# A change to a kernel

A Trainium2 kernel in raw Bass. Each change is traced through the code before it is run; then its result is given, and at the end why.

## The inputs

From the reference program:

~~~python
D_MODEL = 1024
BATCH = 1
SEQ = 512
DEPTH = 1
Q_BLOCK = 128
EPS = 1e-6
MLA_HEADS = 8
MLA_Q_LORA = 384
MLA_KV_LORA = 256
MLA_NOPE = 128
MLA_ROPE = 64
MLA_V = 128
ROPE_BASE = 10000.0
DSA_HEADS = 8
DSA_HEAD_DIM = 128
IDX_HEADS = 8
IDX_DIM = 64
DSA_TOPK_MAX = 256
NSA_HEADS = 8
NSA_GROUPS = 2
NSA_HEAD_DIM = 128
CMP_STRIDE = 16
CMP_LEN = 2 * CMP_STRIDE
CMP_HIDDEN = 256
SEL_BLOCK = 64
SEL_COUNT = 16
WINDOW = 512
REL_BUCKETS = 32
REL_MAX_DIST = 128
REL_HEADS = DSA_HEADS + NSA_HEADS
MEM_LEN = 256
CROSS_HEADS = 4
CROSS_HEAD_DIM = D_MODEL // CROSS_HEADS
D_FF = 4 * D_MODEL
N_BRANCH = 3
BRANCH_WIDTH = D_MODEL
NORM_PRE_MIX, NORM_POST_MIX, NORM_PRE_CROSS, NORM_MEM, NORM_POST_CROSS, NORM_PRE_MLP, NORM_POST_MLP = 0, 1, 2, 3, 4, 5, 6
N_NORMS = 7
D_IN = sum(IN_WIDTHS)
kernel_name = 'hybrid_mla_dsa_nsa_gated_block'
_drawn_inputs = setup_inputs
def setup_inputs(seed: int = 0) -> dict:
    key = jax.random.key(seed)
    ks = jax.random.split(key, 20)
    f32 = jnp.float32
    def nrm(k, shape):
        return jax.random.normal(k, shape, f32)
    def w(k, shape, fan_in):
        return nrm(k, shape) * fan_in ** -0.5
    dk = NSA_HEAD_DIM
    return {
        'x': nrm(ks[0], (BATCH, SEQ, D_MODEL)),
        'mem': nrm(ks[1], (BATCH, MEM_LEN, D_MODEL)),
        'positions': jnp.tile(jnp.arange(SEQ, dtype=jnp.int32)[None, :], (BATCH, 1)),
        'rel_bias': 0.5 * nrm(ks[2], (REL_BUCKETS, REL_HEADS)),
        'norm_gains': 1.0 + 0.05 * nrm(ks[3], (DEPTH, N_NORMS, D_MODEL)),
        'w_in': w(ks[4], (DEPTH, D_MODEL, D_IN), D_MODEL),
        'mla_q_norm': 1.0 + 0.05 * nrm(ks[5], (DEPTH, MLA_Q_LORA)),
        'mla_kv_norm': 1.0 + 0.05 * nrm(ks[6], (DEPTH, MLA_KV_LORA)),
        'mla_w_uq': w(ks[7], (DEPTH, MLA_Q_LORA, MLA_HEADS * (MLA_NOPE + MLA_ROPE)), MLA_Q_LORA),
        'mla_w_ukv': w(ks[8], (DEPTH, MLA_KV_LORA, MLA_HEADS * (MLA_NOPE + MLA_V)), MLA_KV_LORA),
        'nsa_cmp_pos': 0.5 * nrm(ks[9], (DEPTH, 2, CMP_LEN, dk)),
        'nsa_cmp_w1': w(ks[10], (DEPTH, 2, CMP_LEN * dk, CMP_HIDDEN), CMP_LEN * dk),
        'nsa_cmp_w2': w(ks[11], (DEPTH, 2, CMP_HIDDEN, dk), CMP_HIDDEN),
        'w_branch': w(ks[12], (DEPTH, N_BRANCH, BRANCH_WIDTH, D_MODEL), BRANCH_WIDTH),
        'w_out': w(ks[13], (DEPTH, D_MODEL, D_MODEL), D_MODEL),
        'cross_wq': w(ks[14], (DEPTH, D_MODEL, D_MODEL), D_MODEL),
        'cross_wkv': w(ks[15], (DEPTH, D_MODEL, 2 * D_MODEL), D_MODEL),
        'cross_wo': w(ks[16], (DEPTH, D_MODEL, D_MODEL), D_MODEL),
        'mlp_w1': w(ks[17], (DEPTH, D_MODEL, D_FF), D_MODEL),
        'mlp_w2': w(ks[18], (DEPTH, D_FF, D_MODEL), D_FF),
    }
def setup_inputs(seed=0):
    import zlib
    import numpy as np
    out = dict(_drawn_inputs(seed))
    spreads = {}
    factors = {'mla_q_norm': 3.792, 'mla_kv_norm': 2.708}
    for name, (base, spread) in spreads.items():
        noise = np.random.default_rng([zlib.crc32(name.encode()), seed]).standard_normal(out[name].shape)
        drawn = base * np.exp(spread * noise) if base else spread * noise
        out[name] = __import__('jax').numpy.asarray(drawn.astype(out[name].dtype))
    for name, factor in factors.items():
        out[name] = (out[name] * factor).astype(out[name].dtype)
    return out
~~~

## The kernel

This version passes the check below. Parts that the changes do not touch are left out, as marked.

~~~python
from contextlib import ExitStack
import numpy as np
import concourse.bass as bass
import concourse.mybir as mybir
F32 = mybir.dt.float32
F32R = mybir.dt.float32r
I32 = mybir.dt.int32
ALU = mybir.AluOpType
ACT = mybir.ActivationFunctionType
AX = mybir.AxisListType.X
P = 128
T = 512
NT = T // P
D = 1024
KD = D // P
# ... lines 16 to 26 left out
SW = 256
GROUPS = D // SW
# ... lines 29 to 54 left out
def layer(nc, a, out):
# ... lines 56 to 58 left out
    def at(name, shape, kb, dt=F32):
        return nc.alloc_sbuf_tensor_at(name, shape, dt, offset=base + int(kb * KB))
    def sem(name):
        return ctx.enter_context(nc.semaphore(name))
    with ctx:
        raw = [at(f"raw{i}", [P, KD, SW], 8 * i) for i in range(2)]
        wh = [at(f"weight_high{i}", [P, KD, SW], 16 + 8 * i, F32R) for i in range(2)]
        wl = [at(f"weight_low{i}", [P, KD, SW], 32 + 8 * i, F32R) for i in range(2)]
# ... lines 67 to 70 left out
        merged = at("merged", [P, KD, T], 112)
# ... lines 72 to 117 left out
        mgH = at("merged_high", [P, KD, T], 140, F32R)
        mgL = at("merged_low", [P, KD, T], 156, F32R)
        yN = at("y_rows", [P, NT, D], 80)
        XN = at("residual_rows", [P, NT, D], 186)
        gainPost = [at("gain_post0", [P, D], 172), at("gain_post1", [P, D], 180), at("gain_post2", [P, D], 72)]
        gainPre = [at("gain_pre0", [P, D], 176), at("gain_pre1", [P, D], 172)]
# ... lines 124 to 129 stand in the diff
        heldL = [at("held_low0", [P, KD, SW], 104, F32R), at("held_low1", [P, KD, SW], 120, F32R)]
        kxT = at("cross_k", [P, KD, MEM], 112)
        vxN = at("cross_v", [P, 2, D], 120)
# ... lines 133 to 175 left out
        G = [ps("dense0", [P, 2, T]), ps("dense1", [P, 2, T])]
        SS = ps("score", [P, 2, T])
        S = [SS[:, 0, :], SS[:, 1, :]]
        W = ps("turned", [P, 2, T])
# ... lines 180 to 191 left out
        def wide(tile, k, c):
            return flat(tile)[:, 0:k * c].rearrange("p (k c) -> p k c", c=c)
# ... lines 194 to 196 left out
        def rows(name, *i):
            w = a[name][0]
            for j in i:
                w = w[j]
            return w.rearrange("(k p) c -> p k c", p=P)
        slabs, slab_at = [], {}
        def slab(name, pieces):
            slab_at[name] = len(slabs)
            slabs.append(pieces)
# ... lines 206 to 217 left out
        def merge_slabs(b, after=lambda name, n: None):
# ... lines 219 to 240 left out
        def compress_slabs(name, n):
            if n:
                nsa_slab("cw", compress_step(name, n))
            elif name == "bp":
                slab(("kc",), square_slab(win, C_KC, C_KC + SW))
                slab(("vc",), square_slab(win, C_VC, C_VC + SW))
        merge_slabs(1, compress_slabs)
        NSA_BEGIN = [("nq", 0), ("cw", (1, 2)), ("kk", 0), ("cw", (1, 3)), ("vv", 0)]
        for name, i in NSA_BEGIN:
            nsa_slab(name, i)
        for name, i in (("nq", 1), ("nq", 2), ("kk", 1), ("vv", 1), ("nq", 3)):
            nsa_slab(name, i)
# ... lines 253 to 261 stand in the diff
            for kk in range(2):
                row_slab(("cv", n, kk), rows("cross_wkv")[:, :, D:2 * D], n, kk)
        for n in range(GROUPS):
            slab(("cq", n), square_slab(rows("cross_wq"), n * SW, (n + 1) * SW))
        for kk in range(2):
            for n in range(2):
                row_slab(("co", n, kk), rows("cross_wo"), n, kk)
        FIRST_UP = len(slabs)
        SEGMENTS, FORMS = 4, 7
# ... lines 271 to 292 left out
        for g in range(SEGMENTS - 1):
            for i, place in enumerate((spareRaw[0], upRaw[0], spareRaw[0], spareRaw[2], upRaw[1], spareRaw[1], upRaw[1])):
                raw_place[slab_at["form", g, i]] = place
        for i, place in enumerate((*spareRaw, upRaw[0])):
# ... lines 297 to 308 stand in the diff
            step = KD // pieces_of[s]
            return [(dst[:, k:k + step, :], src[:, k:k + step, :]) for k in range(0, KD, step)]
        def split_pieces(s, dst, src):
            if s == slab_at["lat", 2]:
                return [(dst[:, :, 0:P + 32], src[:, :, 0:P + 32])]
            if s == slab_at["krik",]:
                return [(dst[:, :, 0:P], src[:, :, 0:P])]
# ... lines 316 to 323 left out
        product_at, takers, ready_at, used_at = {}, [], {}, {}
        events = [0]
        def part(s):
            events[0] += 1
            used_at[s] = events[0]
        def product(name, taker, s=None):
            product_at[name] = len(takers)
            takers.append(taker)
            part(s)
            ready_at[name] = events[0]
# ... lines 334 to 363 left out
        def merge_products(b, after=lambda name, n: None):
# ... lines 365 to 375 left out
        for name, i in NSA_BEGIN:
# ... lines 377 to 379 left out
            if name == "vv":
                product("hidT", "A")
            product((name, i), {"nq": "A", "kk": "V", "vv": "A"}[name], slab_at[name, i])
        product("cmp", "V")
# ... lines 384 to 398 stand in the diff
            part(slab_at["cv", n, 0])
            product(("cv", n), "A", slab_at["cv", n, 1])
        for n in range(GROUPS):
            product(("cq", n), "A", slab_at["cq", n])
# ... lines 403 to 430 left out
        place_free[slab_at["co", 0, 1]] = used_at[slab_at["cq", 2]]
        place_free[slab_at["co", 1, 1]] = ready_at["cq", 3]
        place_free[slab_at["up", 1]] = used_at[slab_at["co", 1, 0]]
        def row_bank(name, n, t):
            g = product_at[(*name, 0, 0)]
            return G[(g + (n if name == ("co",) else t // 2)) % 2][:, t % 2, :]
        def form_pair(g, i):
# ... lines 438 to 444 stand in the diff
        NSA_TILES = 4 * NT + 2
        def tile_order(unit):
            return range(NT - 1, -1, -1) if unit % 2 else range(NT)
# ... lines 448 to 465 left out
        product_ready = sem("product_ready")
        taken = {"A": sem("product_taken_by_act"), "V": sem("product_taken_by_dve")}
# ... lines 468 to 508 left out
        merged_ready = sem("merged_ready")
# ... lines 510 to 520 left out
        row_squared = [sem(f"row_squares{j}") for j in range(3)]
# ... lines 522 to 541 left out
        catt_high = sem("cross_attended_high")
        catt_taken = sem("cross_attended_taken")
        up_relu = sem("up_relu")
# ... lines 545 to 551 stand in the diff
        quarter_added = [sem(f"down_quarter_added{i}") for i in range(3)]
        form_copied = sem("form_products_copied")
        form_taken = sem("form_products_taken")
# ... lines 555 to 571 left out
        scratch = nc.dram_tensor("bias_scratch", (16, T + P), F32, kind="Internal").ap()
# ... lines 573 to 576 left out
        def _(sp):
            def load_rows(t):
                sp.dma_start(xN[:, t, :], out_row(a["x"])[:, t, :]).then_inc(s_x[t], 16)
            def load(s):
                if s >= 2:
                    sp.wait_ge(low_ready, split_at[s - 2])
                for src, view in slabs[s]:
                    sp.dma_start(view(raw[s % 2]), src).then_inc(loaded[s % 2], 16)
            first, second = half_pieces(0, raw[0], slabs[0][0][0])
            load_rows(0)
            sp.dma_start(*first).then_inc(s_first, 16)
            load_rows(1)
            sp.dma_start(*second).then_inc(loaded[0], 16)
            for t in range(2, NT):
                load_rows(t)
            sp.dma_start(gainRows[0:56, :], a["norm_gains"][0].rearrange("n (k p) -> (n k) p", p=P)).then_inc(s_setup, 16)
            sp.dma_start(gainRows[56:59, :], a["mla_q_norm"][0].rearrange("(k p) -> k p", p=P)).then_inc(s_setup, 16)
            sp.dma_start(gainRows[59:61, :], a["mla_kv_norm"][0].rearrange("(k p) -> k p", p=P)).then_inc(s_setup, 16)
            sp.dma_start(posRows[:, :], a["nsa_cmp_pos"][0].rearrange("n l d -> (n l) d")).then_inc(s_setup, 16)
            sp.dma_start(tab[:, :], a["rel_bias"]).then_inc(s_setup, 16)
            sp.dma_start(onehot[:, :], a["c_onehot"]).then_inc(s_setup, 16)
            load(1)
            sp.dma_start(turn, a["c_turn"]).then_inc(s_pos, 16)
            sp.dma_start(posI[:, :], a["positions"][0].partition_broadcast(P)).then_inc(s_pos, 16)
            sp.dma_start(strip0[:, :], a["c_strip"]).then_inc(s_strip0, 16)
            for s in range(2, slab_at["cw", 0, 0]):
                load(s)
            sp.wait_ge(attended_taken, 16)
            sp.dma_start(cmpW2[:, :, :, :].rearrange("p n k d -> p (n k) d"),
# ... lines 606 to 611 stand in the diff
            def load_up(u):
                sp.dma_start(upRaw[u % 2][:, :, :], slabs[slab_at["up", u]][0][0]).then_inc(up_loaded[u % 2], 16)
            def load_quarter(place, g, k, n, signal):
                sp.dma_start(wide(place, 4, T), quarter(g, k, n)).then_inc(signal, 16)
            def load_down(i, signal):
                sp.dma_start(wide(raw_place[slab_at["down", i // 2, i % 2]], 4, T),
                             slabs[slab_at["down", i // 2, i % 2]][0][0]).then_inc(signal, 16)
            for g in range(SEGMENTS):
# ... lines 620 to 633 left out
                else:
                    sp.wait_ge(low_ready, split_at[FIRST_UP - 2])
                    load_up(0)
                    sp.wait_ge(low_ready, split_at[FIRST_UP - 1])
# ... lines 638 to 642 left out
                    sp.wait_ge(hrow_ready[1], NT)
                    sp.dma_start(kept, XN[:, :, :]).then_inc(spilled, 16)
                    sp.wait_ge(spilled, 16)
# ... lines 646 to 665 left out
        def _(pe):
            def free(g):
                if g >= 2:
                    pe.wait_ge(taken[takers[g - 2]], taken_count[g - 2])
            def slab_half(s, half):
                pe.wait_ge(low_ready, split_at[s] - pieces_of[s] + 1 + half)
            def blocks3(out_ap, wide_pair, move_pair, first, last):
                (ah, al), (bh, bl) = wide_pair, move_pair
                pe.matmul(out_ap, ah, bh, start=first, stop=False)
                pe.matmul(out_ap, ah, bl, start=False, stop=False)
                return pe.matmul(out_ap, al, bh, start=False, stop=last)
# ... lines 677 to 770 left out
            def index_pair():
                for half in range(2):
                    n = index_next[0]
                    i, h = 1 + n // 8, n % 8
                    rows = slice(64 * half, 64 * half + 64)
# ... lines 776 to 832 left out
            lat = (latH, latL)
# ... lines 834 to 1027 left out
            def turn_memory(i):
                pe.wait_ge(mem_scaled, 2)
                if i:
                    pe.wait_ge(mem_taken, i)
                for c in range(4):
                    for t in range(2):
                        col = c % 2 * MEM + t * P
                        mm = pe.transpose(S[c // 2][:, col:col + P], memN[:, t, (4 * i + c) * P:(4 * i + c + 1) * P], ident[:, :])
                mm.then_inc(mem_turned, 1)
            def free_tile(name, n, t):
                g = product_at[(*name, n - 1, t)] if n else product_at[(*name, 0, 0)] - 2 + t // 2
                pe.wait_ge(taken[takers[g]], taken_count[g])
            def rows_tile(s, name, n, t, act, a0, first, last):
                high, low = wide(split_high(s), 4, T), wide(split_low(s), 4, T)
                c = slice(t * P, (t + 1) * P)
                if t == 0:
                    slab_half(s, 0)
                for k in range(4):
                    if t == 0 and k == 2 and s in halved:
                        slab_half(s, 1)
                    if name == ("co",) and t < 2:
                        pe.wait_ge(catt_taken, a0 + k + 1)
                    mm = blocks3(row_bank(name, n, t), (act[0][:, a0 + k, c], act[1][:, a0 + k, c]), (high[:, k, :], low[:, k, :]),
                                 first and k == 0, last and k == 3)
                return mm
            def turn_hidden_rows(j, t):
                pe.wait_ge(hrow_ready[j], t + 1)
                if t >= 2:
                    pe.wait_ge(hlow[j], t - 1)
# ... lines 1057 to 1090 stand in the diff
                free(g)
                for kk in range(2):
                    s = slab_at["cv", n, kk]
                    high, low = wide(wh[s % 2], 4, T), wide(wl[s % 2], 4, T)
                    slab_half(s, 0)
# ... lines 1096 to 1122 left out
            def cross_score(n, i):
                if i == 0:
                    pe.wait_ge(taken["A"], taken_count[product_at["cq", n]])
# ... lines 1126 to 1245 left out
        def _(act):
            roots = [0]
            def ready(name):
                act.wait_ge(product_ready, ready_at[name])
            def copy(dst, src, scale=1.0):
                return nc.scalar.activation(dst, src, ACT.Copy, scale=scale)
            def high(s):
                if s >= SLABS:
                    return
                act.wait_ge(*source_ready[s])
                if s >= 2:
                    act.wait_ge(product_ready, place_free[s])
                if s in halved:
                    for dst, src in half_pieces(s, split_high(s), raw_place[s]):
                        copy(dst, src).then_inc(high_ready, 1)
                    return
                for dst, src in split_pieces(s, split_high(s), raw_place[s]):
                    ins = copy(dst, src)
                ins.then_inc(high_ready, 1)
# ... lines 1265 to 1350 left out
            def turned_begin(heads, m):
                rows = [t for _, tiles in heads for t in tiles]
# ... lines 1353 to 1373 left out
            for p in range(4):
# ... lines 1375 to 1389 left out
                copy(kT[:, :, :], bank(("m3", p))[:, :, :]).then_inc(taken["A"], 1)
# ... lines 1391 to 1398 left out
                copy(vN[:, :, :], bank(("m4", p))[:, :, :].rearrange("p b (t c) -> p (b t) c", c=SW)).then_inc(taken["A"], 1)
# ... lines 1400 to 1403 left out
            def merge(b, tiles, first_tile):
                heads = [(8 * b + 6 + h, tiles) for h in range(2)]
                turned_begin(heads, first_tile)
                for n in range(GROUPS):
# ... lines 1408 to 1410 left out
                    if n or b:
                        last = product_at["bp", b, n - 1] if n else product_at["bp", b - 1, GROUPS - 1]
                        act.wait_ge(taken["V"], taken_count[last])
# ... lines 1414 to 1416 left out
                    if b == 1 and n:
                        high(slab_at["cw", *compress_step("bg", n)] + 2)
                    else:
# ... lines 1420 to 1425 stand in the diff
                        if n == 2:
                            compress_hidden(0)
                    elif b == 1:
                        compress_inputs()
            def compress_inputs():
                for kv, (name, dst) in enumerate((("kc", kcT), ("vc", vcT))):
                    ready(name)
                    copy(dst[:, :, :], bank(name)[:, :, :]).then_inc(taken["A"], 1)
# ... lines 1434 to 1436 left out
                    for r in range(2):
                        ins = copy(v[:, :, r * NC:(r + 1) * NC], flat_[:, r, :, :])
                    ins.then_inc(flat_high, 1)
            def compress_hidden(kv):
                ready(("hid", kv))
                copy(hidR[:, kv, :], S[kv][0:4 * NC, 0:SW]).then_inc(hid_taken, 1)
# ... lines 1443 to 1448 stand in the diff
                if p == 0:
                    act.wait_ge(taken["V"], taken_count[product_at["bp", 0, GROUPS - 1]])
                copy(qT[:, :, :], bank(("dq", p))[:, :, :], HEAD_SCALE).then_inc(taken["A"], 1)
# ... lines 1452 to 1461 left out
                copy(vN[:, :, :], bank(("dv", p))[:, :, :].rearrange("p b (t c) -> p (b t) c", c=SW)).then_inc(taken["A"], 1)
# ... lines 1463 to 1468 left out
            def nsa_query(p):
                ready(("nq", p))
                copy(qT[:, :, :], bank(("nq", p))[:, :, :], HEAD_SCALE).then_inc(taken["A"], 1)
            def nsa_value(r):
                ready(("vv", r))
                copy(vN[:, :, :], bank(("vv", r))[:, :, :].rearrange("p b (t c) -> p (b t) c", c=SW)).then_inc(taken["A"], 1)
# ... lines 1475 to 1511 left out
            def row_square(j, n, t, src):
                u = squares[j]
                squares[j] += 1
                if u >= 2:
                    act.wait_ge(row_squared[j], u - 1)
                nc.scalar.activation(squareJunk[:, u % 2 * T:(u % 2 + 1) * T], src, ACT.Square,
                                     accum_out=rowSquares[j][:, 4 * n + t:4 * n + t + 1]).then_inc(row_squared[j], 1)
            def projection_square(j, name, n, t):
                ready((*name, n, t))
                row_square(j, n, t, row_bank(name, n, t))
            def row_root(j, t):
                act.wait_ge(row_summed[j], t + 1)
                r = rowRoot[j][:, t:t + 1]
                nc.scalar.activation(r, r, ACT.Sqrt, bias=eps, scale=1.0 / D).then_inc(row_rooted[j], 1)
            def pre_root(j, t):
                act.wait_ge(row_squared[j], squares[j])
# ... lines 1528 to 1531 left out
                nc.scalar.activation(r, r, ACT.Sqrt, bias=eps, scale=1.0 / D).then_inc(pre_rooted[j], 1)
            def hidden_tile_high(j, t):
# ... lines 1534 to 1539 stand in the diff
                    act.wait_ge(memsum_ready, t)
                nc.scalar.activation(squareJunk[:, :], memN[:, t, :], ACT.Square,
                                     accum_out=stat[:, t:t + 1]).then_inc(memsum_ready, 1)
            act.wait_ge(memroot_ready, 1)
            root(nstat[:, 0:2])
            def mem_split(i):
                act.wait_ge(mem_turned, i + 1)
                for c in range(4):
# ... lines 1548 to 1564 stand in the diff
            pre_root(0, 1)
            pre_root(0, 2)
            high(slab_at["ck", 2] + 2)
# ... lines 1568 to 1570 left out
            for n in range(2):
# ... lines 1572 to 1575 left out
                copy(vxN[:, :, n * T:(n + 1) * T], bank(("cv", n))[:, :, :]).then_inc(taken["A"], 1)
# ... lines 1577 to 1580 left out
            def cross_turned(n):
                for j in range(2):
                    m = 2 * n + j
                    act.wait_ge(cturned_ready, m + 1)
                    copy(probXT[:, j, :], (PT, S[0])[j][:, :]).then_inc(cprobsT_ready, 1)
            def cross_heads(n):
                for b in range(2):
                    act.wait_ge(catt_ready, 2 * n + b + 1)
                    copy(coH[:, 2 * n + b, :], (OT, S[1])[b][:, :]).then_inc(catt_high, 1)
# ... lines 1590 to 1681 left out
        def _(dve):
            steps = [0]
            V = nc.vector
            def link(ins):
                steps[0] += 1
                ins.then_inc(dve_step, 1)
                dve.wait_ge(dve_step, steps[0])
            def ready(name):
                dve.wait_ge(product_ready, ready_at[name])
            def bank(name):
                return G[product_at[name] % 2]
            def low(s):
                if s >= SLABS:
                    return
                if s in halved:
                    halves = zip(half_pieces(s, split_low(s), raw_place[s]), half_pieces(s, split_high(s), raw_place[s]))
                    for n, ((dst, src), (hi, _)) in enumerate(halves):
                        dve.wait_ge(high_ready, split_at[s] - pieces_of[s] + 1 + n)
                        V.tensor_tensor(dst, src, hi.bitcast(F32), ALU.subtract).then_inc(low_ready, 1)
                    return
                dve.wait_ge(high_ready, split_at[s])
                pieces = zip(split_pieces(s, split_low(s), raw_place[s]), split_pieces(s, split_high(s), raw_place[s]))
                for (dst, src), (hi, _) in pieces:
                    ins = V.tensor_tensor(dst, src, hi.bitcast(F32), ALU.subtract)
                ins.then_inc(low_ready, 1)
# ... lines 1707 to 1770 left out
                V.tensor_tensor(dst[:, :], dst[:, :], ropeTmp[:, :], ALU.add).then_inc(taken["V"], 1)
# ... lines 1772 to 1784 left out
                V.tensor_copy(ikT[64:128, :], b[64:128, 0, :]).then_inc(taken["V"], 1)
# ... lines 1786 to 1814 left out
            def index_add(first, last):
                for n in range(first, last):
# ... lines 1817 to 1821 left out
                    else:
                        dve.wait_ge(index_added, n)
                        ins = V.scalar_tensor_tensor(iscore_of(i), r, iw[:, i, h:h + 1], iscore_of(i), ALU.mult, ALU.add)
# ... lines 1825 to 1849 left out
            def normalise(u, slot, gate=None):
# ... lines 1851 to 1853 left out
                if gate is not None:
                    link(ins)
                    ins = V.tensor_tensor(r, r, gate, ALU.mult)
# ... lines 1857 to 1864 left out
            def split_key(h):
                link(V.tensor_copy(krH[h][:, :], krT[h][:, :]))
                ins = V.tensor_tensor(krL[h][:, :], krT[h][:, :], krH[h][:, :].bitcast(F32), ALU.subtract)
# ... lines 1868 to 1870 left out
            def split_query():
# ... lines 1872 to 1874 left out
                for h in range(2):
                    for x in range(2):
                        hi, lo = 64 * x + 32 * h, 64 * x + 32 - 32 * h
                        ins = V.tensor_tensor(qrS[h][lo:lo + 32, :], qrT[hi:hi + 32, :], qrS[h][hi:hi + 32, :].bitcast(F32),
                                              ALU.subtract)
                ins.then_inc(rope_split, 1)
            for p in range(4):
                s = slab_at["uq", p]
                rotate(("m2", p), qrT)
                if p:
                    dve.wait_ge(taken["V"], taken_count[product_at["m2", p]])
# ... lines 1886 to 1903 left out
            def merge(b):
                for n in range(GROUPS):
# ... lines 1906 to 1910 left out
                        select(12 + 9 * n, 4)
                    if b == 1 and n:
                        low(slab_at["cw", *compress_step("bg", n)] + 2)
# ... lines 1914 to 1919 stand in the diff
                        k = (b - 1) * GROUPS + n
                        if k:
                            dve.wait_ge(merge_added, k)
                        ins = V.tensor_tensor(gated[:, :, :], bank(("bp", b, n))[:, :, :], sig[:, :, :], ALU.mult)
                    else:
                        ins = V.tensor_tensor(merged[:, 2 * n:2 * n + 2, :], bank(("bp", b, n))[:, :, :], sig[:, :, :], ALU.mult)
# ... lines 1926 to 1932 left out
                    if b == 1 and n == 0:
                        compress_inputs()
            def merged_low(n):
# ... lines 1936 to 1941 stand in the diff
                dve.wait_ge(s_ident, 16)
                V.tensor_tensor(fold[:, :], ident[0:4 * NC, 0:2 * NC], ident[0:4 * NC, 2 * NC:4 * NC], ALU.add)
                for kv, src in enumerate((kcT, vcT)):
                    name = ("kc", "vc")[kv]
                    dve.wait_ge(taken["A"], taken_count[product_at[name]])
                    if kv:
                        dve.wait_ge(flat_split, 1)
                    for r in range(2):
                        row = src[:, r, :]
                        window = bass.AP(row.tensor, row.offset, [row.ap[0], (1, 32), (16, NC)])
                        ins = V.tensor_tensor(flat_[:, r, :, :], window, posT[:, kv * 32:(kv + 1) * 32].unsqueeze(2).broadcast_to((P, 32, NC)), ALU.add)
# ... lines 1953 to 1956 left out
                    for r in range(2):
                        ins = V.tensor_tensor(v[:, :, (2 + r) * NC:(3 + r) * NC], flat_[:, r, :, :],
# ... lines 1959 to 1986 left out
                V.tensor_copy(kT[:, :, :], bank(("kk", r))[:, :, :]).then_inc(taken["V"], 1)
# ... lines 1988 to 1994 left out
            for p in range(4):
# ... lines 1996 to 2015 left out
                for h in range(2):
# ... lines 2017 to 2019 left out
                    V.tensor_tensor(t, SCORE[n % 3][:, 0:P].rearrange("p (t c) -> p t c", c=32)[:, :, 0:NC], late[:, :, :], ALU.add).then_inc(score_taken, 1)
# ... lines 2021 to 2024 left out
                    V.tensor_tensor(t, t, m.unsqueeze(2).broadcast_to((P, NT, NC)), ALU.subtract).then_inc(cmpmax_ready, 1)
# ... lines 2026 to 2031 left out
                for h in range(2):
                    dve.wait_ge(cmpexp_done, 2 * p + h + 1)
                    m, s_, q = (x[:, 4 * h:4 * h + 4] for x in (maxC, totC, rC))
                    link(V.tensor_reduce(s_, probC[:, h, :, 0:NC], AX, ALU.add))
                    link(V.tensor_scalar(m, s_, 0.0, None, ALU.is_equal))
                    link(V.tensor_tensor(s_, s_, m, ALU.add))
                    link(V.reciprocal(q, s_))
                    link(V.tensor_tensor(q, q, gateN[:, :, 2 * p + h], ALU.mult))
                    t = probC[:, h, :, 0:NC]
# ... lines 2041 to 2046 stand in the diff
            link(V.reciprocal(rstat[:, 0:2], nstat[:, 0:2]))
            for t in range(2):
                V.tensor_scalar(memN[:, t, :], memN[:, t, :], rstat[:, t:t + 1], None, ALU.mult).then_inc(mem_scaled, 1)
            def cross_key(n):
                ready(("ck", n))
                V.tensor_copy(kxT[:, 2 * n:2 * n + 2, :], bank(("ck", n))[:, :, 0:MEM]).then_inc(taken["V"], 1)
                low(slab_at["ck", n] + 2)
            def row_evict(j, name, n, t):
                dve.wait_ge(row_squared[j], row_rank(name, n, t) + 1)
                c = slice(n * T, (n + 1) * T)
                V.tensor_tensor(yN[:, t, c], row_bank(name, n, t), gainPost[j][:, c], ALU.mult).then_inc(taken["V"], 1)
            def row_sum(j, t):
                dve.wait_ge(row_squared[j], row_rank((("wo",), ("co",), ("down",))[j], 1, t) + 1)
                q = rowSquares[j]
                V.tensor_tensor(rowRoot[j][:, t:t + 1], q[:, t:t + 1], q[:, 4 + t:5 + t], ALU.add).then_inc(row_summed[j], 1)
            def row_residual(j, t):
                dve.wait_ge(row_rooted[j], t + 1)
                link(V.reciprocal(rowRstd[j][:, t:t + 1], rowRoot[j][:, t:t + 1]))
                V.scalar_tensor_tensor(XN[:, t, :], yN[:, t, :], rowRstd[j][:, t:t + 1], XN[:, t, :],
                                       ALU.mult, ALU.add).then_inc(resid_ready[j], 1)
            def hidden_row(j, t):
                dve.wait_ge(pre_rooted[j], t + 1)
                link(V.reciprocal(preRstd[j][:, t:t + 1], preRoot[j][:, t:t + 1]))
                V.scalar_tensor_tensor(yN[:, t, :], XN[:, t, :], preRstd[j][:, t:t + 1], gainPre[j][:, :],
                                       ALU.mult, ALU.mult).then_inc(hrow_ready[j], 1)
            def hidden_tile_low(j, t):
                c = slice(t * P, (t + 1) * P)
                dve.wait_ge(hhigh[j], t + 1)
                V.tensor_tensor(hTL[:, :, c], (W, SS)[t % 2][:, :, :].rearrange("p b (k c) -> p (b k) c", c=P),
                                hTH[:, :, c].bitcast(F32), ALU.subtract).then_inc(hlow[j], 1)
            def mem_low(i):
                dve.wait_ge(mem_high, i + 1)
                for c in range(4):
# ... lines 2080 to 2098 stand in the diff
                    hidden_row(0, 1)
                    hidden_row(0, 2)
                cross_key(n)
# ... lines 2102 to 2113 left out
            def cross_low(n):
                for b in range(2):
                    c = 2 * n + b
                    dve.wait_ge(catt_high, c + 1)
                    V.tensor_tensor(coL[:, c, :], (OT, S[1])[b][:, :], coH[:, c, :].bitcast(F32), ALU.subtract).then_inc(catt_taken, 1)
# ... lines 2119 to 2164 left out
            def up_sums(u):
# ... lines 2166 to 2169 left out
                a11, a21 = (h1[:, u % 2, 0, h * 2 * P:(h + 1) * 2 * P] for h in range(2))
                a12, a22 = (h1[:, u % 2, 1, h * 2 * P:(h + 1) * 2 * P] for h in range(2))
# ... lines 2172 to 2219 left out
            for n in range(2):
                low(slab_at["down", 0, n] + 2)
                for t in range(NT):
                    ready(("down", n, t))
                    V.tensor_tensor(corner(n, t), row_bank(("down",), n, t), corner(n, t), ALU.add).then_inc(taken["V"], 1)
                    if n:
                        dve.wait_ge(taken["V"], taken_count[product_at["down", 1, t]])
                        V.tensor_tensor(scaled[:, t, :], corner(1, t), gainPost[2][:, T:], ALU.mult).then_inc(last_scaled, 1)
# ... lines 2228 to 2232 left out
                        V.scalar_tensor_tensor(XA[:, t, T:], scaled[:, t, :], rowRstd[2][:, t:t + 1], XA[:, t, T:],
                                               ALU.mult, ALU.add).then_inc(out_ready, 1)
                        dve.wait_ge(first_scaled, t + 1)
                        V.scalar_tensor_tensor(XA[:, t, 0:T], corner(0, t), rowRstd[2][:, t:t + 1], XA[:, t, 0:T],
                                               ALU.mult, ALU.add).then_inc(out_ready, 1)
                if n == 0:
                    for t in range(NT):
                        dve.wait_ge(row_squared[2], t + 1)
                        V.tensor_tensor(corner(0, t), corner(0, t), gainPost[2][:, 0:T], ALU.mult).then_inc(first_scaled, 1)
        @block.gpsimd
        def _(pool):
# ... lines 2244 to 2249 left out
            def load_strips(k):
                src = bass.AP(scratch.tensor, 2 * k * (T + P) + 1, [(1, P), (T + P, 2), (1, T)])
                pool.dma_start(strips[:, k % 2, :, :], src).then_inc(strips_loaded[k % 2], 16)
            pool.wait_ge(scratch_written, 16)
# ... lines 2254 to 2261 stand in the diff
                        load_strips(p + 1)
                pool.wait_ge(strips_loaded[p % 2], 16 * (p // 2 + 1))
                for h in range(2):
                    for i in range(1, NT):
                        cols = (i + 1) * P
                        ins = Q.tensor_tensor(biased[:, h, TRI[i]:TRI[i] + cols], strip_of(p, h, cols),
                                              selb[:, TRI[i] - P:TRI[i] - P + cols], ALU.add)
                    ins.then_inc(biased_ready, 1)
            def merge(b):
                for n in range(GROUPS):
# ... lines 2272 to 2274 left out
                    pool.wait_ge(taken["V"], taken_count[product_at["bp", b, n]])
                    m = merged[:, 2 * n:2 * n + 2, :]
                    Q.tensor_tensor(m, m, gated[:, :, :], ALU.add).then_inc(merge_added, 1)
# ... lines 2278 to 2325 left out
~~~

## The check

Each version is built for the chip and then run in the instruction-level simulator with its race detector on. The run must end, and the outputs must be finite and agree with the reference within bounds. A version can fail by a data race, a semaphore race, a deadlock, NaN or inf, wrong values, a read of memory that it has not written, or a refusal by the build. The simulator fills memory that was never written with NaN and refuses most reads of bytes that still belong to an earlier tile.

## Change 1, to the kernel above

~~~diff
--- before.py
+++ after.py
@@ -124,6 +124,9 @@
         squareJunk = at("square_junk", [P, D], 202)
         scaled = at("y_scaled", [P, NT, T], 64)
         memN = at("mem_rows", [P, 2, D], 64)
+        mgSH = at("merged_sums_high", [P, KD, T], 48, F32R)
+        mgSL = at("merged_sums_low", [P, KD, T], 112, F32R)
+        woX = [at(f"wo_sum{i}", [P, 2, T], 128 + 4 * i) for i in range(2)]
         memH = at("mem_high", [P, KD, MEM], 96, F32R)
         memL = at("mem_low", [P, KD, MEM], 104, F32R)
         heldH = [at("held_high0", [P, KD, SW], 96, F32R), at("held_high1", [P, KD, SW], 112, F32R)]
@@ -253,9 +256,12 @@
         merge_slabs(2)
         def row_slab(name, w, n, kk, k0=0):
             slab(name, [(w[:, k0 + 4 * kk:k0 + 4 * kk + 4, n * T:(n + 1) * T], lambda t: wide(t, 4, T))])
-        for n in range(2):
-            for kk in range(2):
-                row_slab(("wo", n, kk), rows("w_out"), n, kk)
+        w_out = rows("w_out")
+        woSums = nc.dram_tensor("wo_weight_sums", (4, P, 4, T), F32, kind="Internal").ap()
+        def wo_quarter(k, n):
+            return w_out[:, k:KD:2, n * T:(n + 1) * T]
+        for i, src in enumerate((wo_quarter(0, 0), wo_quarter(1, 0), woSums[0], woSums[1], wo_quarter(1, 1), woSums[2], woSums[3])):
+            slab(("wo", i), [(src, lambda t: wide(t, 4, T))])
         for n in range(GROUPS):
             slab(("ck", n), square_slab(rows("cross_wkv"), n * SW, (n + 1) * SW))
         for n in range(2):
@@ -297,12 +303,13 @@
             raw_place[slab_at["down", i // 2, i % 2]] = place
         halved = {slab_at[name] for name in slab_at if name[0] in ("cw", "ck", "cv")}
         halved |= {slab_at[name, 1, n] for name in ("bg", "bp") for n in range(1, GROUPS)}
-        halved |= {slab_at[name] for name in (("lat", 0), ("nq", 0), ("kk", 0), ("vv", 0), ("cq", 0), ("wo", 0, 0),
+        halved |= {slab_at[name] for name in (("lat", 0), ("nq", 0), ("kk", 0), ("vv", 0), ("cq", 0), *(("wo", i) for i in range(7)),
                                               ("up", 0), ("up", 1), ("up", 4), ("up", 8), ("up", 12))}
         halved |= {slab_at["form", g, i] for g in range(SEGMENTS - 1) for i in range(FORMS)}
         pieces_of = {s: 2 if s in halved else 1 for s in range(SLABS)}
         pieces_of.update({slab_at[name]: 4 for name in (("bp", 1, 1), ("bg", 1, 2), ("bp", 1, 2), ("bg", 1, 3),
                                                         ("bp", 1, 3), ("nq", 0), ("kk", 0), ("vv", 0))})
+        pieces_of[slab_at["wo", 2]] = 4
         pieces_of.update({slab_at["form", g, 2]: 4 for g in range(SEGMENTS - 1)})
         split_at = [sum(pieces_of[i] for i in range(s + 1)) for s in range(SLABS)]
         def half_pieces(s, dst, src):
@@ -384,15 +391,8 @@
         for name, i in (("nq", 1), ("nq", 2), ("kk", 1), ("vv", 1), ("nq", 3)):
             product((name, i), {"nq": "A", "kk": "V", "vv": "A"}[name], slab_at[name, i])
         merge_products(2)
-        def row_products(name):
-            part(slab_at[(*name, 0, 0)])
-            for t in range(NT):
-                product((*name, 0, t), "V", slab_at[(*name, 0, 1)])
-            for t in range(NT):
-                if t == 0:
-                    part(slab_at[(*name, 1, 0)])
-                product((*name, 1, t), "V", slab_at[(*name, 1, 1)])
-        row_products(("wo",))
+        for i in range(FORMS):
+            product(("wo", i), "A" if i in (0, 2) else "V", slab_at["wo", i])
         for n in range(GROUPS):
             product(("ck", n), "V", slab_at["ck", n])
         for n in range(2):
@@ -438,7 +438,14 @@
             return (G[product_at["up", 4 * g + 2] % 2] if i % 3 == 2 else FORM[i % 3])[:, :, :]
         def corner(n, t):
             return sums[((1, 3), (6, 5))[t // 2][n]][:, t % 2, :]
+        def wo_pair(i):
+            g = product_at["wo", 0]
+            return (G[g % 2], W, G[1 - g % 2])[(0, 1, 2, 0, 1, 2, 1)[i]][:, :, :]
+        def wo_corner(n, t):
+            return yN[:, t, n * T:(n + 1) * T]
         def row_rank(name, n, t):
+            if name == ("wo",):
+                return t + (2 * n if t < 2 else 6 - 2 * n)
             return 4 * (t // 2) + 2 * n + t % 2 if name == ("co",) else NT * n + t
         taken_count = [takers[:i + 1].count(t) for i, t in enumerate(takers)]
         UNITS_MLA, UNITS_DSA = 8, 16
@@ -545,7 +552,11 @@
         up_squared = sem("up_squared")
         up_high = sem("up_high_ready")
         up_ready = sem("up_ready")
-        up_relu_done = sem("up_relu_done")
+        wo_summed = sem("wo_weight_sums_written")
+        wo_scaled = sem("wo_rows_scaled")
+        merged_summed = sem("merged_sums_ready")
+        merged_sums_high = sem("merged_sums_high_ready")
+        merged_sums_low = sem("merged_sums_low_ready")
         up_summed = sem("up_sums_ready")
         up_loaded = [sem("up_slab_loaded0"), sem("up_slab_loaded1")]
         quarter_loaded = [sem(f"down_quarter_loaded{i}") for i in range(3)]
@@ -606,6 +617,8 @@
                          a["nsa_cmp_w2"][0].rearrange("n (k p) d -> p (n k) d", p=P)).then_inc(cmp2_loaded, 16)
             sp.dma_start(late[:, :, :], a["c_late"]).then_inc(cmp2_loaded, 16)
             for s in range(slab_at["cw", 0, 0], FIRST_UP):
+                if s == slab_at["wo", 2]:
+                    sp.wait_ge(wo_summed, 176)
                 load(s)
             def split_done(name):
                 sp.wait_ge(low_ready, split_at[slab_at[name]])
@@ -1057,34 +1070,52 @@
                 for k in range(KD):
                     mm = pe.transpose((W, SS)[t % 2][:, k // 4, k % 4 * P:(k % 4 + 1) * P], yN[:, t, k * P:(k + 1) * P], ident[:, :])
                 mm.then_inc(hturned[j], 1)
-            def row_projection(name, act, chunk_ready, after_slab):
-                for n in range(2):
-                    for kk in range(2):
-                        for k in range(4):
-                            if n == 0:
-                                chunk_ready(4 * kk + k)
-                        for t in range(NT):
-                            if kk == 0:
-                                free_tile(name, n, t)
-                            mm = rows_tile(slab_at[(*name, n, kk)], name, n, t, act, 4 * kk, kk == 0, kk == 1)
-                            if kk or t == NT - 1:
-                                mm.then_inc(product_ready, 1)
-                        if n == 0:
-                            after_slab(kk)
-            def free_rows(name, half):
-                g = product_at[(*name, 1, 2 * half + 1)]
-                pe.wait_ge(taken["V"], taken_count[g])
-            row_projection(("wo",), (mgH, mgL), lambda k: pe.wait_ge(merged_ready, k // 2 + 1), turn_memory)
+            def wo_free(i):
+                if i in (0, 2):
+                    free(product_at["wo", i // 2])
+                elif i > 2:
+                    g = product_at["wo", (0, 1, 2, 4)[i - 3]]
+                    pe.wait_ge(taken[takers[g]], taken_count[g])
+            def wo_pairs(i, t, pairs):
+                s = slab_at["wo", i]
+                high, low = wide(wh[s % 2], 4, T), wide(wl[s % 2], 4, T)
+                rowsH, rowsL = (mgSH, mgSL) if 2 <= i < 6 else (mgH, mgL)
+                odd, half = ((0, 0), (1, 0), (1, 1), (0, 0), (1, 0), (0, 1), (1, 1))[i]
+                c = slice(half * 2 * P + t * P, half * 2 * P + (t + 1) * P)
+                for q in pairs:
+                    if q == 0 and t == 0:
+                        wo_free(i)
+                    if t == 0 and q * pieces_of[s] % 4 == 0:
+                        slab_half(s, q * pieces_of[s] // 4)
+                    if t == 0 and i == 0:
+                        pe.wait_ge(merged_ready, q + 1)
+                    if t == 0 and i == 2:
+                        pe.wait_ge(merged_sums_low, q + 1)
+                    mm = blocks3(wo_pair(i)[:, t, :], (rowsH[:, 2 * q + odd, c], rowsL[:, 2 * q + odd, c]),
+                                 (high[:, q, :], low[:, q, :]), q == 0, q == 3)
+                if q == 3 and t == 1:
+                    mm.then_inc(product_ready, 1)
+            for pairs in (range(3), range(3, 4)):
+                for i in range(2):
+                    for t in range(2):
+                        wo_pairs(i, t, pairs)
+            turn_memory(0)
+            for i in range(2, FORMS):
+                for t in range(2):
+                    wo_pairs(i, t, range(4))
+                if i == 3:
+                    turn_memory(1)
             pe.wait_ge(mem_taken, 2)
             mem = (memH, memL)
             for n in range(GROUPS):
                 g = product_at["ck", n]
                 if n < 2:
-                    free_rows(("wo",), n)
+                    pe.wait_ge(taken["V"], taken_count[product_at["wo", (5, 3)[n]]])
                 else:
                     free(g)
                 t_mode(slab_at["ck", n], [G[g % 2][:, b, 0:MEM] for b in range(2)], both, KD, mem).then_inc(product_ready, 1)
                 if n == GROUPS - 1:
+                    pe.wait_ge(taken["V"], taken_count[product_at["wo", FORMS - 1]])
                     turn_hidden_rows(0, 0)
             for n in range(2):
                 g = product_at["cv", n]
@@ -1420,6 +1451,9 @@
                         high(slab_at["bg", b, n] + 2)
                     if b == 2 and n:
                         merged_split(n - 1)
+                    if b == 2 and n == GROUPS - 1:
+                        for q in range(n):
+                            merged_sums_split(q)
                     high(slab_at["bp", b, n] + 2)
                     if b == 1 and n:
                         high(slab_at["cw", *compress_step("bp", n)] + 2)
@@ -1443,6 +1477,9 @@
             def merged_split(n):
                 act.wait_ge(merge_added, GROUPS + n + 1)
                 copy(mgH[:, 2 * n:2 * n + 2, :], merged[:, 2 * n:2 * n + 2, :]).then_inc(merged_high, 1)
+            def merged_sums_split(q):
+                act.wait_ge(merged_summed, q + 1)
+                copy(mgSH[:, 2 * q:2 * q + 2, :], merged[:, 2 * q:2 * q + 2, :]).then_inc(merged_sums_high, 1)
             merge(0, causal, 24)
             for p in range(4):
                 ready(("dq", p))
@@ -1534,6 +1571,7 @@
                 act.wait_ge(hturned[j], t + 1)
                 copy(hTH[:, :, t * P:(t + 1) * P], (W, SS)[t % 2][:, :, :].rearrange("p b (k c) -> p (b k) c", c=P)).then_inc(hhigh[j], 1)
             merged_split(GROUPS - 1)
+            merged_sums_split(GROUPS - 1)
             act.wait_ge(mem_loaded, 16)
             for t in range(2):
                 if t:
@@ -1548,17 +1586,29 @@
                     k = 4 * i + c
                     ins = copy(memH[:, k, :], S[c // 2][:, c % 2 * MEM:(c % 2 + 1) * MEM], gains[:, 24 + k:25 + k])
                 ins.then_inc(mem_high, 1)
-            high(slab_at["wo", 0, 0] + 2)
-            mem_split(0)
+            def wo_square(i, n, t):
+                act.wait_ge(taken["V"], taken_count[product_at["wo", i]])
+                row_square(0, n, t, wo_corner(n, t))
+            for i in range(FORMS):
+                high(slab_at["wo", i] + 2)
+                if i in (0, 2):
+                    ready(("wo", i))
+                    copy(woX[i // 2][:, :, :], wo_pair(i)).then_inc(taken["A"], 1)
+                if i in (1, 3):
+                    mem_split(i // 2)
+                if i == 1:
+                    for t in range(2):
+                        wo_square(1, 0, t)
+                if i == 4:
+                    for t in range(2):
+                        wo_square(4, 1, t)
+                if i == 5:
+                    for t in range(2, NT):
+                        wo_square(5, 1, t)
+            for t in range(2, NT):
+                wo_square(6, 0, t)
             for t in range(NT):
-                projection_square(0, ("wo",), 0, t)
-            high(slab_at["wo", 0, 1] + 2)
-            mem_split(1)
-            high(slab_at["wo", 1, 0] + 2)
-            for t in range(NT):
-                projection_square(0, ("wo",), 1, t)
                 row_root(0, t)
-            high(slab_at["wo", 1, 1] + 2)
             high(slab_at["ck", 0] + 2)
             pre_root(0, 0)
             high(slab_at["ck", 1] + 2)
@@ -1914,6 +1964,10 @@
                         low(slab_at["bp", b, n] + 2)
                     if b == 2 and n:
                         merged_low(n - 1)
+                        merged_sums(n - 1)
+                    if b == 2 and n == GROUPS - 1:
+                        for q in range(n):
+                            merged_sum_low(q)
                     ready(("bp", b, n))
                     dve.wait_ge(taken["A"], taken_count[product_at["bg", b, n]])
                     if b:
@@ -1936,6 +1990,18 @@
                 dve.wait_ge(merged_high, n + 1)
                 c = slice(2 * n, 2 * n + 2)
                 V.tensor_tensor(mgL[:, c, :], merged[:, c, :], mgH[:, c, :].bitcast(F32), ALU.subtract).then_inc(merged_ready, 1)
+            def merged_sums(q):
+                dve.wait_ge(merged_ready, q + 1)
+                a11, a21 = (merged[:, 2 * q, h * 2 * P:(h + 1) * 2 * P] for h in range(2))
+                a12, a22 = (merged[:, 2 * q + 1, h * 2 * P:(h + 1) * 2 * P] for h in range(2))
+                link(V.tensor_tensor(a22, a21, a22, ALU.subtract))
+                link(V.tensor_tensor(a21, a21, a11, ALU.subtract))
+                link(V.tensor_tensor(a11, a11, a22, ALU.subtract))
+                V.tensor_tensor(a12, a11, a12, ALU.subtract).then_inc(merged_summed, 1)
+            def merged_sum_low(q):
+                dve.wait_ge(merged_sums_high, q + 1)
+                c = slice(2 * q, 2 * q + 2)
+                V.tensor_tensor(mgSL[:, c, :], merged[:, c, :], mgSH[:, c, :].bitcast(F32), ALU.subtract).then_inc(merged_sums_low, 1)
             def compress_inputs():
                 for t in flatS:
                     V.memset(t[:, 2 * FLAT:].bitcast(F32), 0.0)
@@ -2041,6 +2107,8 @@
                     V.tensor_tensor(t, t, q.unsqueeze(2).broadcast_to((P, NT, NC)), ALU.mult).then_inc(probs_ready, 1)
             merge(2)
             merged_low(GROUPS - 1)
+            merged_sums(GROUPS - 1)
+            merged_sum_low(GROUPS - 1)
             dve.wait_ge(memsum_ready, 2)
             root_arg(nstat[:, 0:2], stat[:, 0:2], D).then_inc(memroot_ready, 1)
             dve.wait_ge(root_done, 6)
@@ -2080,19 +2148,47 @@
                     k = 4 * i + c
                     ins = rest(memL[:, k, :], S[c // 2][:, c % 2 * MEM:(c % 2 + 1) * MEM], memH[:, k, :], gains[:, 24 + k:25 + k])
                 ins.then_inc(mem_taken, 1)
-            low(slab_at["wo", 0, 0] + 2)
+            def wo_gain(n, t):
+                dve.wait_ge(row_squared[0], row_rank(("wo",), n, t) + 1)
+                y = wo_corner(n, t)
+                V.tensor_tensor(y, y, gainPost[0][:, n * T:(n + 1) * T], ALU.mult).then_inc(wo_scaled, 1)
+            def wo_form(i):
+                low(slab_at["wo", i] + 2)
+                ready(("wo", i))
+            half = [slice(0, T), slice(T, D)]
+            X1, X2 = (t[:, :, :] for t in woX)
+            wo_form(0)
+            wo_form(1)
+            dve.wait_ge(taken["A"], taken_count[product_at["wo", 0]])
+            V.tensor_tensor(yN[:, 0:2, half[0]], wo_pair(1), X1, ALU.add).then_inc(taken["V"], 1)
             mem_low(0)
+            wo_form(2)
             dve.wait_ge(gains_loaded, 48)
             dve.wait_ge(x2_loaded, 16)
-            for t in range(NT):
-                row_evict(0, ("wo",), 0, t)
-            low(slab_at["wo", 0, 1] + 2)
+            for t in range(2):
+                wo_gain(0, t)
+            wo_form(3)
+            V.tensor_tensor(X1, wo_pair(3), X1, ALU.subtract).then_inc(taken["V"], 1)
+            dve.wait_ge(taken["V"], taken_count[product_at["wo", 3]])
+            dve.wait_ge(taken["A"], taken_count[product_at["wo", 2]])
+            link(V.tensor_tensor(X2, X2, X1, ALU.add))
             mem_low(1)
-            low(slab_at["wo", 1, 0] + 2)
-            for t in range(NT):
-                row_evict(0, ("wo",), 1, t)
+            wo_form(4)
+            V.tensor_tensor(yN[:, 0:2, half[1]], X2, wo_pair(4), ALU.subtract).then_inc(taken["V"], 1)
+            wo_form(5)
+            link(V.tensor_tensor(X1, X1, wo_pair(5), ALU.add))
+            V.tensor_tensor(yN[:, 2:4, half[1]], X2, wo_pair(5), ALU.add).then_inc(taken["V"], 1)
+            for t in range(2):
+                wo_gain(1, t)
                 row_sum(0, t)
-            low(slab_at["wo", 1, 1] + 2)
+            wo_form(6)
+            V.tensor_tensor(yN[:, 2:4, half[0]], wo_pair(6), X1, ALU.subtract).then_inc(taken["V"], 1)
+            for t in range(2, NT):
+                wo_gain(1, t)
+            for t in range(2, NT):
+                wo_gain(0, t)
+                row_sum(0, t)
+            dve.wait_ge(wo_scaled, 2 * NT)
             for n in range(GROUPS):
                 row_residual(0, n)
                 if n == 3:
@@ -2254,8 +2350,26 @@
             pool.wait_ge(product_ready, ready_at["m4", 3])
             load_strips(0)
             load_strips(1)
+            def sum_wo(j, k, n, add=True):
+                if add:
+                    pool.dma_start(woSums[j], wo_quarter(k, n), accum_op=ALU.add).then_inc(wo_summed, 16)
+                else:
+                    pool.dma_start(woSums[j], wo_quarter(k, n)).then_inc(wo_summed, 16)
+            for j, k, n in ((0, 0, 0), (1, 0, 0), (2, 0, 1), (3, 0, 0)):
+                sum_wo(j, k, n, False)
             pool.wait_ge(selection_ready, NT - 1)
             for p in range(4):
+                if p == 1:
+                    pool.wait_ge(wo_summed, 64)
+                    for j, k, n in ((0, 0, 1), (1, 0, 1), (2, 1, 1), (3, 0, 1)):
+                        sum_wo(j, k, n)
+                elif p == 2:
+                    pool.wait_ge(wo_summed, 128)
+                    for j, k, n in ((1, 1, 1), (3, 1, 1)):
+                        sum_wo(j, k, n)
+                elif p == 3:
+                    pool.wait_ge(wo_summed, 160)
+                    sum_wo(3, 1, 0)
                 if p:
                     pool.wait_ge(score_taken, (UNITS_MLA + 2 * p) * NT)
                     if p < 3:
~~~

### Trace

1. Hunks in order.
- Allocations: `mgSH` 48–64 KiB, `mgSL` 112–128 (the bytes of `merged`), `woX` 128–132 and 132–136.
- Slabs: four `("wo", n, kk)` slabs become seven `("wo", i)`; the DRAM tensor `woSums` is new.
- All seven are `halved`; `wo 2` has 4 pieces.
- Products: 8 become 7, takers A for 0 and 2, V for the rest.
- `wo_pair` (banks of G and W), `wo_corner` (yN) and a new `row_rank` branch for `("wo",)`.
- Semaphores: five new, `up_relu_done` removed.
- SP waits `wo_summed` 176 before loading `wo 2`.
- PE: `wo_free`, `wo_pairs`; new waits before ck and before the hidden transpose.
- ACT: `merged_sums_split`, the wo loop, squares, roots.
- DVE: `merged_sums`, `merged_sum_low`, the wo forms, gains, row sums.
- Pool: eleven DMAs into `woSums`.

2. Are the formulas right? Write A11, A21 for the even chunk's token halves and A12, A22 for the odd chunk's. `merged_sums` gives a22' = A21−A22, a21' = A21−A11, a11' = A11−A21+A22, a12' = a11'−A12. The Pool leaves woSums[0] = B11+B12, [1] = B11+B12+B22, [2] = B12+B22, [3] = all four quarters. With products M0..M6: C11 = M0+M1; C12 = M2+M3−M0−M4; C22 = M2+M3−M0+M5; C21 = M6−(M3−M0+M5). These are a Winograd scheme with signs moved, and the DVE adds and subtracts match term by term.

3. Are the weight sums ordered? `wo_summed` rises by 16 per DMA: 4 copies make 64, 4 adds 128, 2 adds 160, 1 add 176. Each Pool wait equals the full total of every DMA issued so far, so no partial count can satisfy it. The Trainium skill's DMA page allows accumulate only from GpSimd and asks for a wait on the earlier DMA's completion before another accumulate on the same bytes; `pool.wait_ge(wo_summed, 64)`, 128 and 160 provide that. SP's 176 covers the read.

4. Is `mgSL` over `merged` safe? `merged_sum_low(q)` reads and writes the same elements at the same addresses, after `merged_sums_high` reaches q+1, so ACT's read is done. Before that, `merged_sums(q)` waits `merged_ready` q+1, which follows the mgH copy and the mgL subtract. Inside it, links separate each dependent operation. PE reads mgSL after `merged_sums_low` q+1. Other tenants of 48–64 and 128–136 are in left-out lines, so those bytes cannot be settled here.

5. PSUM banks. Let g be the product number of wo 0. The pairs are G[g%2], W, G[1−g%2], then the same three again, then W. Form 0 waits for g−2 and form 2 for g−1 through `free`. Forms 3, 4, 5, 6 wait for forms 0, 1, 2, 4. ck 0 is g+7, bank G[1−g%2], last used by form 5; ck 1 takes G[g%2], last used by form 3. The tuple `(5, 3)[n]` agrees. The hidden transpose into W waits for form 6. Form 1 has no wait of its own for W; PE has already passed `merged_ready` 3 by then, and the earlier readers of W are largely unprinted.

6. Slab pieces. Two pieces: `slab_half` runs at q = 0 and 2 with halves 0 and 1. Four pieces (`wo 2`): at every q with half q; each piece is two SW columns groups, 512 words, one k row of T. The counts fit. product_ready rises once per form, and `product` numbers one event per form: equal.

7. takers. ACT increments `taken["A"]` for forms 0 and 2; DVE increments `taken["V"]` once each for 1, 3, 4, 5, 6, in product order. Correct.

8. Do the row-square waits match the order of squares? ACT issues `wo_square(1, 0, t)` for t = 0, 1: increments 1, 2. Then `wo_square(4, 1, t)`: 3, 4. Then `wo_square(5, 1, t)` for t = 2, 3: 5, 6. Then `wo_square(6, 0, t)` for t = 2, 3: 7, 8. Each is one increment of `row_squared[0]`, eight in all.
The rank is `return t + (2 * n if t < 2 else 6 - 2 * n)`.
- (n,t) = (0,0), (0,1), (1,0), (1,1): 0, 1, 2, 3. These match.
- (1,2), (1,3): 2+4 = 6 and 7. Actual places 4 and 5.
- (0,2), (0,3): 2+6 = 8 and 9. Actual places 6 and 7.

9. Consequence on DVE. After form 6, `wo_gain(1, 2)` waits 7 and `wo_gain(1, 3)` waits 8. ACT's `wo_square(6, 0, t)` needs only `taken["V"]` of form 6, already incremented, so 8 is reached and both pass, merely late. Then `wo_gain(0, 2)` executes `dve.wait_ge(row_squared[0], 9)`.

10. Can a ninth increment arrive? After `wo_square(6, 0, 3)` ACT runs `row_root(0, t)` for t = 0..3. Roots 0 and 1 have `row_summed` 1 and 2 from the t = 0, 1 sums. Root 2 waits `row_summed` 3, produced by `row_sum(0, 2)`, which stands on DVE after `wo_gain(0, 2)`. So ACT waits for DVE and DVE waits for a square from ACT. Anything in `pre_root` that might square more stands after these roots on ACT, and needs `row_residual`, also later on DVE. `row_square` on ACT is the only printed increment of `row_squared`. The cycle closes on every schedule.

11. Remaining ACT/DVE order up to there: `high(wo i+2)` needs form i's product; form i needs slab i, split one or two steps earlier. `wo_square(1, ...)` precedes `wo_gain(0, t)`, t < 2, with waits 1 and 2: satisfied. `wo_square(4, ...)` precedes `wo_gain(1, t)`, waits 3 and 4, and `row_sum` for t < 2 uses the same ranks: satisfied. No earlier stop appears.

12. Weighing. Algebra, banks, weight sums and slab counts hold on the printed lines. Unprinted tenants of 48–64 and 128–136 KiB leave a possible race. The rank offset 6 where the order of squares needs 4 is certain: DVE would wait for 9 where only 8 can come, while ACT waits for `row_summed` 3. The forecast is a deadlock.

Verdict before the run: it deadlocks (chance of passing: 3 in 100).

### Result

The version deadlocked.

~~~text
DeadlockException: Deadlock detected!
simulate(): machine quiescent with 11 timeline(s) still parked — deadlock:
  Core 0: DVE is stuck at I-11732 (TensorTensor, kernel.py:2154): row_squares0 (Sem175) is 8 and must be >= 9. Everything found on this core that adds to it has run; ACT I-9550 (Activation, kernel.py:1554) is the last in program order.
  Core 0: PE is stuck at I-5797 (EventSemaphore, just before kernel.py:687): product_taken_by_dve (Sem120) is 33 and must be >= 34. DVE I-11745 (TensorCopy, kernel.py:2120) would add 1, but comes 7 instructions after I-11732, where DVE is stuck; 19 more instructions would add to it.
  Core 0: ACT is stuck at I-9556 (Activation, kernel.py:1562): row_sums0 (Sem178) is 2 and must be >= 3. DVE I-11734 (TensorTensor, kernel.py:2129) would add 1, but comes 1 instruction after I-11732, where DVE is stuck; 1 more instruction would add to it.
  Core 0: PL is stuck at I-12527 (DMACopy, kernel.py:2403): hidden_low_again0 (Sem196) is 0 and must be >= 4. DVE 
~~~

## Trying a fix

Steps 8 to 10 found this fault. DVE is stuck in `wo_gain(0, 2)` with `row_squares0` at 8 against 9; ACT waits for `row_sums0` 3. A repair can rank the t >= 2 squares 4, 5, 6, 7, their actual places; offset 4 does so at the source.

~~~diff
--- before.py
+++ after.py
@@ -446,5 +446,5 @@
         def row_rank(name, n, t):
             if name == ("wo",):
-                return t + (2 * n if t < 2 else 6 - 2 * n)
+                return t + (2 * n if t < 2 else 4 - 2 * n)
             return 4 * (t // 2) + 2 * n + t % 2 if name == ("co",) else NT * n + t
         taken_count = [takers[:i + 1].count(t) for i, t in enumerate(takers)]
~~~

The ranks of (1,2), (1,3), (0,2), (0,3) become 4, 5, 6, 7, so no wait exceeds 8. `row_sum(0, t)` for t >= 2 then waits only 5 or 6, but DVE has passed 7 or 8 in `wo_gain(0, t)` just before. The patch adds no counts or bytes. The risk lies behind the old stop: seven slabs and products change parities used by left-out cross and MLP lines. A pass is more likely than not. Chance of passing: 77 in 100.

The patched version passed the check.

The run confirms that offset 4 lets every rank wait end; the patched version was not run on a chip. The patch cures the fault, adds no extra order and keeps the whole change. The parity risk named in the forecast rested partly on left-out lines, and the run showed no fault there. `row_sum` still asks for the n = 1 rank; for t >= 2 it relies on the preceding `wo_gain(0, t)`.

## Why change 1 failed

A wait for more increments than are ever issued cannot end; this follows from the code. Before the change `NT * n + t` matched ACT's order, all tokens of n = 0 and then all of n = 1. The new order needed a rank that follows it in both branches. The Trainium skill's page on hangs lists an unsatisfiable semaphore wait among the causes, so a chip would hang too (not run).

The trace in hindsight. The forecast of a deadlock was right, and steps 8 to 10 decided it. The algebra in step 2, the DMA totals in step 3 and the bank turns in step 5 hold on a recount.

Steps 4, 5 and 12 left open the unprinted tenants of 48–64 and 128–136 KiB and W's earlier readers. The patched version keeps those lines and differs only in `row_rank`, so its pass shows that the simulator found no race there.

To carry over. When a change reorders the instructions that increment a semaphore and a formula turns each item into a wait count, list the increments in issue order and compare every rank, checking that the highest wait does not exceed the total.
